# A change to a kernel

A Trainium2 kernel in raw Bass. Each change is traced through the code before it is run; then its result is given, and at the end why.

## The inputs

From the reference program:

~~~python
D_MODEL = 1024
BATCH = 1
SEQ = 256
DEPTH = 2
CHUNK = 64
N_MIXERS = 2
N_SSM_LAYERS = (DEPTH + N_MIXERS - 1) // N_MIXERS
N_ATTN_LAYERS = DEPTH // N_MIXERS
SSM_GROUP = 16
SSM_GROUPS = D_MODEL // SSM_GROUP
SSM_STATE = 64
DT_MIN = 1e-3
DT_MAX = 1e-1
DIFF_HEAD_DIM = 64
DIFF_HEADS = D_MODEL // (2 * DIFF_HEAD_DIM)
V_HEAD_DIM = 2 * DIFF_HEAD_DIM
ROPE_THETA = 10000.0
Q_BLOCK = 128
N_EXPERT_GROUPS = 4
EXPERTS_PER_GROUP = 8
TOP_K = 2
D_EXPERT = D_MODEL // 4
EPS = 1e-6
kernel_name = "hybrid_s5_diffattn_hiermoe_stream"
_drawn_inputs = setup_inputs
def setup_inputs(seed: int = 0) -> dict:
    key = jax.random.key(seed)
    ks = jax.random.split(key, 32)
    f32 = jnp.float32
    def nrm(k, shape, scale):
        return jax.random.normal(k, shape, f32) * scale
    NA, NB, L = N_SSM_LAYERS, N_ATTN_LAYERS, DEPTH
    G, P, HG = SSM_GROUPS, SSM_STATE, SSM_GROUP
    NG, NE, F = N_EXPERT_GROUPS, EXPERTS_PER_GROUP, D_EXPERT
    D = D_MODEL
    n_idx = jnp.arange(P, dtype=f32)
    return {
        'x': nrm(ks[0], (BATCH, SEQ, D), 1.0),
        'norm_mix_g': 1.0 + nrm(ks[1], (L, D), 0.02),
        'norm_ffn_g': 1.0 + nrm(ks[2], (L, D), 0.02),
        'final_norm_g': 1.0 + nrm(ks[3], (D,), 0.02),
        'ssm_w_in': nrm(ks[4], (NA, D, D), D ** -0.5),
        'ssm_lam_re': -0.5 + nrm(ks[5], (NA, G, P), 0.01),
        'ssm_lam_im': math.pi * n_idx + nrm(ks[6], (NA, G, P), 0.01),
        'ssm_log_dt': jax.random.uniform(ks[7], (NA, G), f32, math.log(DT_MIN), math.log(DT_MAX)),
        'ssm_b_re': nrm(ks[8], (NA, G, P, HG), (0.5 / HG) ** 0.5),
        'ssm_b_im': nrm(ks[9], (NA, G, P, HG), (0.5 / HG) ** 0.5),
        'ssm_c_re': nrm(ks[10], (NA, G, HG, P), (0.5 / P) ** 0.5),
        'ssm_c_im': nrm(ks[11], (NA, G, HG, P), (0.5 / P) ** 0.5),
        'ssm_d': nrm(ks[12], (NA, D), 1.0),
        'ssm_w_glu': nrm(ks[13], (NA, D, 2 * D), D ** -0.5),
        'attn_w_qkv': nrm(ks[14], (NB, D, 3 * D), D ** -0.5),
        'attn_lambda_q1': nrm(ks[15], (NB, DIFF_HEAD_DIM), 0.1),
        'attn_lambda_k1': nrm(ks[16], (NB, DIFF_HEAD_DIM), 0.1),
        'attn_lambda_q2': nrm(ks[17], (NB, DIFF_HEAD_DIM), 0.1),
        'attn_lambda_k2': nrm(ks[18], (NB, DIFF_HEAD_DIM), 0.1),
        'attn_subln_g': 1.0 + nrm(ks[19], (NB, V_HEAD_DIM), 0.02),
        'attn_w_o': nrm(ks[20], (NB, D, D), D ** -0.5),
        'moe_w_router_group': nrm(ks[21], (L, D, NG), D ** -0.5),
        'moe_b_router_group': nrm(ks[22], (L, NG), 0.01),
        'moe_w_router_expert': nrm(ks[23], (L, D, NG, NE), D ** -0.5),
        'moe_b_router_expert': nrm(ks[24], (L, NG, NE), 0.01),
        'moe_w_gate': nrm(ks[25], (L, NG, NE, D, F), D ** -0.5),
        'moe_w_up': nrm(ks[26], (L, NG, NE, D, F), D ** -0.5),
        'moe_w_down': nrm(ks[27], (L, NG, NE, F, D), F ** -0.5),
    }
def setup_inputs(seed=0):
    import zlib
    import numpy as np
    out = dict(_drawn_inputs(seed))
    spreads = {}
    factors = {'final_norm_g': 3.013, 'ssm_lam_re': 8.0, 'attn_subln_g': 3.108}
    for name, (base, spread) in spreads.items():
        noise = np.random.default_rng([zlib.crc32(name.encode()), seed]).standard_normal(out[name].shape)
        drawn = base * np.exp(spread * noise) if base else spread * noise
        out[name] = __import__('jax').numpy.asarray(drawn.astype(out[name].dtype))
    for name, factor in factors.items():
        out[name] = (out[name] * factor).astype(out[name].dtype)
    return out
~~~

## The kernel

This version passes the check below. Parts that the changes do not touch are left out, as marked.

~~~python
import math
from contextlib import ExitStack
import numpy as np
import concourse.bass as bass
from concourse import mybir
F32 = mybir.dt.float32
I32 = mybir.dt.int32
BF16 = mybir.dt.bfloat16
ALU = mybir.AluOpType
ACT = mybir.ActivationFunctionType
AX = mybir.AxisListType
P = 128
D = 1024
T = 256
TT = T // P
KD = D // P
EPS = 1e-6
SB = 4
M = T // SB
PAIRS = 32
PC = 32
OCT = 8
H = 8
DH = 64
CHUNK = 64
NG, NE, FE = 4, 8, 256
E = NG * NE
QE = 4
NQ = E // QE
SLOTS = 32
MAXPASS = T // SLOTS
UNIT = 4096
UNITS = 6
NO = -1.0e30
C_ID = 0
C_BEFORE = C_ID + P
C_ONES = C_BEFORE + P
C_SLOT = C_ONES + P
C_SKIP = C_SLOT + T + SLOTS
C_ROPE = C_SKIP + PC
C_STEP = C_ROPE + TT * 4 * 32
C_UPTO = C_STEP + NQ * 7
C_TURN = C_UPTO + 9 * 8
C_N = C_TURN + 1
def constants():
# ... lines 46 to 56 left out
    for tt in range(TT):
        c[:, C_ROPE + 128 * tt:C_ROPE + 128 * (tt + 1)] = rope[tt]
    c[:, C_STEP:C_STEP + NQ * 7] = np.tile(SLOTS * np.arange(1, 8), NQ)
# ... lines 60 to 62 left out
def spread(ap, axis, n):
    a = ap.unsqueeze(axis)
    shape = list(a.shape)
    shape[axis] = n
    return a.to_broadcast(shape)
def build(nc, a, out):
    with ExitStack() as ctx:
        ctx.enter_context(nc.allow_non_contiguous_dma(reason="short runs of the small parameters"))
        def sb(name, shape, dt=F32):
            return ctx.enter_context(nc.sbuf_tensor(name, shape, dt))
        def sem(name):
            return ctx.enter_context(nc.semaphore(name))
        ring = sb("ring", [P, UNITS, UNIT])
# ... lines 76 to 84 left out
        work = sb("work", [P, 18560])
        ps = ctx.enter_context(nc.psum_tensor("ps", [P, 8, 512], F32))
        ident = con[:, C_ID:C_ID + P]
        before = con[:, C_BEFORE:C_BEFORE + P]
        ones = con[:, C_ONES:C_ONES + P]
        def part(off, n):
            return work[:, off:off + n]
        Fw = part(0, 4096).rearrange("p (r c) -> p r c", r=PAIRS)
        W2 = part(4096, 8192).rearrange("p (i r c) -> p i r c", i=2, r=PAIRS)
        X = part(12288, 64 * M).rearrange("p (o i r m) -> p o i r m", o=PAIRS // OCT, i=2, r=OCT)
# ... lines 95 to 126 left out
        lam2 = work[0:32, 12352:13376].rearrange("p (n c) -> p n c", c=P)
        t3 = xr[:, 0, 0:4, :].rearrange("p k q -> p (k q)")
        t4 = xr[:, 0, 4:8, :].rearrange("p k q -> p (k q)")
        decay = ([pre[:, 6144 + 512 * n:6656 + 512 * n] for n in range(2)] +
                 [xr[:, 1, 4 * n:4 * n + 4, :].rearrange("p k q -> p (k q)") for n in range(2)])
        rot1, rot2 = pre[:, 4096:5120], pre[:, 11264:12288]
        sig = part(12288, 1024).rearrange("p (n c) -> p n c", n=2)
        o = 0
        xg = part(o, 1024).rearrange("p (k s) -> p k s", k=KD)
        o += 1024
        sel = part(o, 128).bitcast(BF16).rearrange("p (a s) -> p a s", a=TT)
        o += 128
        scw = part(o, 256).rearrange("p (a s) -> p a s", a=TT)
# ... lines 140 to 184 left out
        atT = gains[:, 0, :].rearrange("p (b n) -> p b n", b=2)
        groups = [(0, 0, 4, 4, 6, 7, 0), (0, 4, 4, 4, 6, 7, 0),
                  (1, 0, 2, 0, 4, 6, 0), (1, 2, 2, 2, 4, 6, 256), (1, 4, 2, 0, 4, 7, 0), (1, 6, 2, 2, 4, 7, 256)]
        exps = [8, 16, 20, 24, 28, 32]
        s_con, s_x, s_lam, s_bc, s_router, s_gain0, s_gain, s_att, s_wo = (
            sem(n) for n in ("con_in", "x_in", "lam_in", "bc_in", "router_in", "gain0_in", "gain_in", "att_in", "wo_in"))
        landed = [sem(f"landed{u}") for u in range(UNITS)]
        used = [sem(f"used{u}") for u in range(UNITS)]
        out_done = sem("out_done")
        dstep, pstep = sem("dve_steps"), sem("pool_steps")
        squares, var_ready, root_ready, normed = (sem(n) for n in ("squares", "var_ready", "root_ready", "normed"))
        hT_psum, hT_ready = sem("hT_psum"), sem("hT_ready")
        mixed = sem("mixed")
# ... lines 198 to 201 left out
        w1_ready, w2_ready, w1_turned, w1T_ready = (sem(n) for n in ("w1_ready", "w2_ready", "w1_turned", "w1T_ready"))
# ... lines 203 to 207 left out
        y_done, g_ready = sem("y_done"), sem("g_ready")
        glu_done, sig_ready, glu_prod = sem("glu_done"), sem("sig_ready"), sem("glu_prod")
        logits_turned, logits_kept = sem("logits_turned"), sem("logits_kept")
        logits_done, gate_sub, gate_exp, mask_ready, pos_done, cum_ready = (
            sem(n) for n in ("logits_done", "gate_sub", "gate_exp", "mask_ready", "pos_done", "cum_ready"))
# ... lines 213 to 215 left out
        gu_done, sil_ready, hid_ready, hid_turned, down_done, y_ready, scattered, x_added = (
            sem(n) for n in ("gu_done", "sil_ready", "hid_ready", "hid_turned", "down_done",
                             "y_ready", "scattered", "x_added"))
        qkv_done, qkv_kept, v_kept, qk_turned, qkT_ready = (
            sem(n) for n in ("qkv_done", "qkv_kept", "v_kept", "qk_turned", "qkT_ready"))
        lam_sum, lam_exp = sem("lam_sum"), sem("lam_exp")
        scores_done, peak_ready, exp_ready, att_ready, att_turned, attT_ready, av_done = (
            sem(n) for n in ("scores_done", "peak_ready", "exp_ready", "att_ready", "att_turned", "attT_ready", "av_done"))
        osq, ovar, oroot, o_ready, o_turned, oT_ready, wo_done = (
            sem(n) for n in ("osq", "ovar", "oroot", "o_ready", "o_turned", "oT_ready", "wo_done"))
        final_ready = sem("final_ready")
        win = [ring[:, u, :].rearrange("p (k n) -> p k n", k=KD) for u in range(UNITS)]
        gu = [ring[:, u, :].rearrange("p (e g k f) -> p e g k f", e=QE, g=2, k=2) for u in range(4)]
        dn = [ring[:, 4 + u, :].rearrange("p (e n) -> p e n", e=QE) for u in range(2)]
        def qround(l, q):
            return l * (NQ + 1) + 1 + q
        MOST = 2 * MAXPASS * NQ
        def passes_of(eng, l, q):
            return (eng.value_load(cum[l][0:1, bass.ds(q + NQ, 1)], min_val=0, max_val=MOST),
                    eng.value_load(cum[l][0:1, bass.ds(q, 1)], min_val=1, max_val=MAXPASS))
        def passes_through(eng, l):
            return eng.value_load(cum[l][0:1, 2 * NQ:2 * NQ + 1], min_val=0, max_val=MOST)
        def stack(copy, half, n):
            quad, j = n // 4, n % 4
            ups = ps[:, 2 * half:2 * half + 2, :].rearrange("p b n -> p (b n)").rearrange("p (c m s) -> p c m s", c=KD // 2, s=SB)
            dst = U4[32 * j:32 * j + 32, :, :].rearrange("p (c a) m -> p c a m", a=4)[:, 4 * half:4 * half + 4, quad, :]
            return copy(dst, ups[32 * quad:32 * quad + 32, :, :, SB - 1 - j])
        def table_of(o):
            pr = slice(OCT * o, OCT * o + OCT)
            high = lambda i: spread(turns8[:, i, :, pr].rearrange("p n r -> p r n"), 3, 8)
            low = lambda i: spread(turns[:, i, 0:8, pr].rearrange("p n r -> p r n"), 2, 8)
            place = lambda i: table[:, i, pr, :].rearrange("p r (h l) -> p r h l", h=8)
            return high, low, place
        block = ctx.enter_context(nc.Block())
        @block.sync
        def _(sp):
            sp.dma_start(x[:], a["x"].rearrange("b (a p) d -> p (b a) d", p=P)).then_inc(s_x, 16)
            sp.dma_start(con[:], a["con"]).then_inc(s_con, 16)
            def columns(u, w, c0, kp):
                src = w.rearrange("(p k) n -> p k n" if kp else "(k p) n -> p k n", k=KD)
                for half in range(2):
                    sp.dma_start(win[u][:, 4 * half:4 * half + 4, :],
                                 src[:, 4 * half:4 * half + 4, c0:c0 + 512]).then_inc(landed[u], 16)
            sp.dma_start(gains[:, 0, :], a["norm_mix_g"][0].partition_broadcast(P)).then_inc(s_gain0, 16)
            columns(0, a["ssm_w_in"][0], 0, True)
# ... lines 261 to 263 left out
            columns(1, a["ssm_w_in"][0], 512, True)
            for l in range(2):
                sp.dma_start(wr[:, l, :, 0:NG], a["moe_w_router_group"][l].rearrange("(p k) n -> p k n", k=KD)).then_inc(s_router, 16)
                sp.dma_start(wr[:, l, :, NG:], a["moe_w_router_expert"][l].rearrange("(p k) g e -> p k (g e)", k=KD)).then_inc(s_router, 16)
                sp.dma_start(rb[:, l, 0:NG], a["moe_b_router_group"][l].partition_broadcast(P)).then_inc(s_router, 16)
                sp.dma_start(rb[:, l, NG:], a["moe_b_router_expert"][l].rearrange("g e -> (g e)").partition_broadcast(P)).then_inc(s_router, 16)
            sp.wait_ge(v_done, 8)
            sp.wait_ge(w1T_ready, 16)
            sp.wait_ge(k_done, 4)
            columns(3, a["ssm_w_glu"][0], 512, False)
            sp.wait_ge(state, 3)
            sp.wait_ge(last_state, 1)
            for u in (2, 4, 5):
                columns(u, a["ssm_w_glu"][0], 512 * (u - 2), False)
            def quartet(l, q):
                def experts(name):
                    w = a[name][l].rearrange("g e r c -> (g e) (r c)")
                    return w[bass.ds(q * QE, QE), :]
                base = l + 1 + before_q
                for u in range(4):
                    sp.wait_ge(used[u], base)
                    for g, name in enumerate(("moe_w_gate", "moe_w_up")):
                        src = experts(name).rearrange("e (p n) -> p e n", p=P)[:, :, 512 * u:512 * u + 512]
                        sp.dma_start(gu[u][:, :, g, :, :].rearrange("p e k f -> p e (k f)"), src).then_inc(landed[u], 16)
                for u in range(2):
                    sp.wait_ge(used[4 + u], base)
                    src = experts("moe_w_down").rearrange("e (k p n) -> p k e n", k=2, p=P)
                    for half in range(2):
                        sp.dma_start(dn[u][:, 2 * half:2 * half + 2, :],
                                     src[:, u, 2 * half:2 * half + 2, :]).then_inc(landed[4 + u], 16)
            for l in range(2):
                before_q = 0 if l == 0 else total
                quartet(l, 0)
                if l == 0:
                    sp.wait_ge(g_ready, 64)
                    sp.wait_ge(mixed, 4)
                    sp.dma_start(wo, a["attn_w_o"][0].rearrange("(k p) n -> p k n", p=P)).then_inc(s_wo, 16)
                sp.wait_ge(cum_ready, l + 1)
                with sp.Fori(1, NQ) as q:
                    before_q, _ = passes_of(sp, l, q)
                    quartet(l, q)
                total = passes_through(sp, l)
                if l == 0:
                    for u in range(UNITS):
                        sp.wait_ge(used[u], total + 1)
                        columns(u, a["attn_w_qkv"][0], 512 * u, True)
            for tt in range(TT):
                sp.wait_ge(final_ready, tt + 1)
                sp.dma_start(out[0, tt * P:(tt + 1) * P, :], xr[:, tt, :, :].rearrange("p k q -> p (k q)")).then_inc(out_done, 16)
            sp.wait_ge(out_done, 32)
        @block.gpsimd
        def _(pool):
            def gain(i, src):
                pool.dma_start(gains[:, i % 2, :], src.partition_broadcast(P)).then_inc(s_gain, 16)
            def pool_link(ins, n):
                ins.then_inc(pstep, 1)
                pool.wait_ge(pstep, n)
# ... lines 321 to 332 left out
            for o in range(PAIRS // OCT):
# ... lines 334 to 336 left out
                for i in range(2):
                    pool.tensor_tensor(v4(t3), pw(0 if i == 0 else 2), cc(0), ALU.mult).then_inc(pstep, 1)
                    pool_link(pool.tensor_tensor(v4(t4), pw(1 if i == 0 else 0), cc(1), ALU.mult), n + 2)
                    for g in range(2):
# ... lines 341 to 359 left out
            for o in range(3):
# ... lines 361 to 370 left out
                pool.sem_inc(state, 1)
            pool.wait_ge(y_done, PAIRS)
            gain(1, a["norm_ffn_g"][0])
            def split(l):
                for i in range(2):
                    pool.wait_ge(part_ready, 3 * l + i + 1)
                    pool.tensor_tensor(xr[:], xr[:], parts[i], ALU.subtract).then_inc(rest_ready, 1)
            split(0)
            for i, g in ((2, a["norm_mix_g"][1]), (3, a["norm_ffn_g"][1]), (4, a["final_norm_g"])):
                pool.wait_ge(s_gain, 16 * (i - 1))
                pool.wait_ge(normed, 2 * (i - 1))
                if i == 4:
                    pool.wait_ge(mixed, 8)
                gain(i, g)
            split(1)
            pool.wait_ge(s_gain, 64)
        @block.scalar
        def _(act):
            def dma(dst, src, s):
                act.dma_start(dst, src).then_inc(s, 16)
            dma(lam[:, 0, :], a["ssm_lam_re"][0].rearrange("(r g) p -> r (g p)", g=2), s_lam)
            dma(lam[:, 1, :], a["ssm_lam_im"][0].rearrange("(r g) p -> r (g p)", g=2), s_lam)
            dma(small[0:32, 0:2], a["ssm_log_dt"][0].rearrange("(r g) -> r g", g=2), s_lam)
            dma(drep[0:8, :], a["ssm_d"][0].rearrange("(c p) -> c p", p=P), s_lam)
            def norm(i):
                for tt in range(TT):
                    act.activation(xr[:, tt, :, :].rearrange("p k q -> p (k q)"), x[:, tt, :], ACT.Square,
                                   accum_out=small[:, 8 + tt:9 + tt]).then_inc(squares, 1)
                act.wait_ge(var_ready, i + 1)
                act.activation(small[:, 12:14], small[:, 10:12], ACT.Sqrt).then_inc(root_ready, 1)
                if i < 4:
                    act.wait_ge(hT_psum, i + 1)
                    for b in range(4):
                        act.copy(hT[:, 2 * b:2 * b + 2, :].rearrange("p k t -> p (k t)"), ps[:, b, :]).then_inc(hT_ready, 1)
# ... lines 405 to 420 left out
            def first(o):
                for i in range(2):
                    for g in range(2):
                        h = slice(64 * g, 64 * g + 64)
                        act.copy(W1[h, i, :, 0, 16 * g:16 * g + 16], Bb[h, i, OCT * o:OCT * o + OCT, :]).then_inc(w1_first, 1)
            def own(half):
                act.wait_ge(k_ready, half + 1)
                for j in range(SB):
                    for r in range(4):
                        kps = ps[32 * r:32 * r + 32, 6 + half, :].rearrange("p (q n) -> p q n", q=KD // 2)
                        dst = Fw[32 * j:32 * j + 32, 16 * half:16 * half + 16, :].rearrange("p (q a) n -> p q a n", a=4)
                        act.copy(dst[:, :, r, 32 * (3 - j):P], kps[:, :, 0:32 * (j + 1)]).then_inc(f_ready, 1)
            act.wait_ge(u_done, 4)
            act.wait_ge(normed, 2)
# ... lines 435 to 455 left out
            for b in range(4):
                act.wait_ge(y_done, 8 * b + 8)
                for n in range(16):
                    quad, s = n // 4, n % 4
                    src = ps[32 * s:32 * s + 32, b, :].rearrange("p (c a m) -> p c a m", c=2, a=4)[:, :, quad, :]
                    dst = gT[32 * quad:32 * quad + 32, 2 * b:2 * b + 2, :].rearrange("p c (m s) -> p c m s", s=SB)[:, :, :, s]
                    act.activation(dst, src, ACT.Gelu_apprx_tanh).then_inc(g_ready, 1)
            for n in range(4):
                act.wait_ge(glu_done, n + 1)
                if n >= 1:
                    act.wait_ge(mixed, n)
                act.activation(sig[:, 0, :], ps[:, 5 + 2 * (n % 2), :], ACT.Sigmoid).then_inc(sig_ready, 1)
            def moe(l):
                act.wait_ge(logits_turned, l + 1)
                act.copy(lgT[0:NG + E, :], ps[0:NG + E, 4, 0:T]).then_inc(logits_kept, 1)
                act.copy(parts[0], xr[:]).then_inc(part_ready, 1)
                act.wait_ge(gate_sub, 2 * l + 1)
                act.activation(rt[:, 8:16], rt[:, 8:16], ACT.Exp).then_inc(gate_exp, 1)
                act.wait_ge(gate_sub, 2 * l + 2)
                act.activation(rt[:, 128:144], rt[:, 128:144], ACT.Exp).then_inc(gate_exp, 1)
                for i in range(2):
                    act.wait_ge(rest_ready, 2 * l + i + 1)
                    act.copy(parts[i + 1], xr[:]).then_inc(part_ready, 1)
                act.wait_ge(cum_ready, l + 1)
                with act.Fori(0, NQ) as q:
                    n0, passes = passes_of(act, l, q)
                    with act.Fori(0, passes) as p:
                        n = n0 + p
                        act.wait_ge(sw_turned, n + 1)
                        act.copy(kept[:, bass.ds(p, 1), 256:512].rearrange("p n c -> p (n c)"), ps[:, 3, 0:256]).then_inc(sw_ready, 1)
                        act.wait_ge(gathered, 2 * n + 2)
                        act.copy(xg[:, 4:8, :].rearrange("p k s -> p (k s)"), ps[:, 1, :]).then_inc(xg_ready, 1)
                        act.wait_ge(gu_done, n + 1)
                        act.activation(sil, ps[:, 2, 0:256], ACT.Silu).then_inc(sil_ready, 1)
                    with act.Fori(0, passes) as p:
                        n = n0 + p
                        act.wait_ge(sw_ready, n + 1)
                        act.wait_ge(scattered, 2 * n + 1)
                        act.copy(swT, kept[:, bass.ds(p, 1), 256:512].rearrange("p n c -> p (n c)")).then_inc(back_ready, 1)
                        act.wait_ge(down_done, n + 2)
                        act.copy(yy[:, 0:512], ps[:, 4, :]).then_inc(y_ready, 1)
                total = passes_through(act, l)
                act.wait_ge(x_added, 2 * total + 2)
# ... lines 499 to 507 left out
            def keep_v(tt):
                for c in range(4, 6):
                    act.wait_ge(qkv_done, 6 * tt + c + 1)
                    act.copy(vv[:, tt, 512 * c - 2048:512 * c - 1536], ps[:, c if tt == 0 else c % 2, :]).then_inc(v_kept, 1)
            def keep_qk(tt, c):
                act.wait_ge(qk_turned, 4 * tt + c + 1)
                act.copy(qk[:, 4 * c:4 * c + 4, tt * P:(tt + 1) * P],
                         ps[:, (6 if tt == 0 else 2) + c % 2, :].rearrange("p (h t) -> p h t", h=4)).then_inc(qkT_ready, 1)
# ... lines 516 to 528 left out
            def keep_att(g):
                act.wait_ge(att_turned, g + 1)
                if g >= 2:
                    act.wait_ge(av_done, g - 1)
                act.copy(atT[:, g % 2, :], ps[:, groups[g][4], :]).then_inc(attT_ready, 1)
            def keep_o(n):
                act.wait_ge(av_done, (1, 2, 4, 6)[n])
                act.copy(osb[n // 2][:, 512 * (n % 2):512 * (n % 2) + 512], ps[:, (7, 7, 6, 7)[n], :]).then_inc(osq, 1)
            def root_o(b):
                act.wait_ge(ovar, b + 1)
                act.activation(asm[:, 32 + 8 * b:40 + 8 * b], asm[:, 16 + 8 * b:24 + 8 * b], ACT.Sqrt).then_inc(oroot, 1)
            def keep_oT(b, c, bank):
                act.wait_ge(o_turned, 2 * b + c + 1)
                act.copy(oT[:, 4 * c:4 * c + 4, b * P:(b + 1) * P],
                         ps[:, bank, :].rearrange("p (h t) -> p h t", h=4)).then_inc(oT_ready, 1)
# ... lines 544 to 577 left out
        def _(dve):
            count = [0]
            def link(ins):
                count[0] += 1
                ins.then_inc(dstep, 1)
                dve.wait_ge(dstep, count[0])
# ... lines 584 to 603 left out
            L = lambda n: lam[:, n, :]
            V = lambda n: lam2[:, n, :]
# ... lines 606 to 610 left out
            MAGIC = 1.5 * 2.0 ** 23
# ... lines 612 to 619 left out
            PI_IN = 3.1415925
# ... lines 621 to 644 left out
            TP = ps[:, 6, 0:192].rearrange("p (n r) -> p n r", n=6)
# ... lines 646 to 658 left out
            def cmul(dst, n, v, w):
                s = [t1[:, 128 * k:128 * k + 32 * n].rearrange("p (n r) -> p n r", n=n) for k in range(4)]
                TTo(s[0], v(0), w(0), ALU.mult)
                TTo(s[1], v(1), w(1), ALU.mult)
                TTo(s[2], v(0), w(1), ALU.mult)
                link(TTo(s[3], v(1), w(0), ALU.mult))
                TTo(dst(0), s[0], s[1], ALU.subtract)
                link(TTo(dst(1), s[2], s[3], ALU.add))
            def powers(table, lo, n, by, base):
                cmul(lambda i: table[:, i, lo:lo + n, :], n,
                     lambda i: table[:, i, base:base + n, :], lambda i: spread(table[:, i, by, :], 1, n))
            def to_one(table, n):
                s = [t[:, 0:32 * n].rearrange("p (n r) -> p n r", n=n) for t in (t1, t2)]
                v = [table[:, i, 1:n + 1, :] for i in range(2)]
                TTo(s[0], v[0], v[0], ALU.mult)
                link(TTo(s[1], v[1], v[1], ALU.mult))
                link(TTo(s[0], s[0], s[1], ALU.add))
                link(TS(s[0], s[0], -0.5, 1.5, ALU.mult, ALU.add))
                TTo(v[0], v[0], s[0], ALU.mult)
                link(TTo(v[1], v[1], s[0], ALU.mult))
# ... lines 679 to 729 left out
            def tabulate(o):
                high, low, place = table_of(o)
                for i, op in enumerate((ALU.subtract, ALU.add)):
                    TTo(v8(t1), high(0), low(i), ALU.mult)
                    link(TTo(v8(t2), high(1), low(1 - i), ALU.mult))
                    link(TTo(place(i), v8(t1), v8(t2), op))
                dve.sem_inc(table_ready, 1)
# ... lines 737 to 770 left out
            def skips(half):
                dve.wait_ge(k_done, 2 * half + 2)
                taps = ps[:, 6 + half, :].rearrange("p (q n) -> p q n", q=KD // 2)[:, :, 0:PC]
                TTo(taps, taps, skip[:, 4 * half:4 * half + 4, :], ALU.add).then_inc(k_ready, 1)
# ... lines 775 to 788 left out
            def first_best(dst, v, n, best, tmp, least):
                link(RED(best, v, AX.X, ALU.max))
                link(TTo(tmp, v, spread(best, 2, n), ALU.is_equal))
                link(STT(tmp, tmp, -16.0, spread(con[:, C_SLOT:C_SLOT + n], 1, TT), ALU.mult, ALU.add))
                link(RED(least, tmp, AX.X, ALU.min))
                link(TTo(dst, tmp, spread(least, 2, n), ALU.is_equal))
            def moe(l):
# ... lines 796 to 861 left out
                def choose(q, p, builds):
                    for tt in range(TT):
                        TTo(sel4(sel)[:, tt], spread(slot1[:, tt, strip(q)], 2, SLOTS),
                            spread(con[:, slots(p)], 1, QE), ALU.is_equal).then_inc(sel_built, 1)
                    dve.wait_ge(sel_built, 2 * builds)
                    for tt in range(TT):
                        TTo(sel4(scw)[:, tt], sel4(sel)[:, tt],
                            spread(comb[:, tt, strip(q)], 2, SLOTS), ALU.mult).then_inc(sel_ready, 1)
# ... lines 870 to 872 left out
                with dve.Fori(0, NQ) as q:
                    n0, passes = passes_of(dve, l, q)
                    built = n0 + q + (NQ + 1) * l
                    with dve.Fori(0, passes) as p:
# ... lines 877 to 883 left out
                        dve.wait_ge(hid_turned, n + 1)
                        dve.tensor_copy(kept[:, bass.ds(p, 1), 0:256].rearrange("p n c -> p (n c)"), ps[:, 3, 256:512]).then_inc(hidT_kept, 1)
                    dve.wait_ge(hidT_kept, n0 + 2)
                    dve.wait_ge(down_done, n0 + 1)
                    dve.tensor_copy(hidT, kept[:, 0, 0:256]).then_inc(down_ready, 1)
                    dve.wait_ge(sel_ready, 2 * (built + passes) + 3)
                    choose(q + 1, 0, built + passes + 2)
                    with dve.Fori(0, passes) as p:
                        n = n0 + p
                        dve.wait_ge(down_done, n + 2)
                        dve.tensor_copy(yy[:, 512:1024], ps[:, 5, :]).then_inc(y_ready, 1)
                        dve.tensor_copy(hidT, kept[:, bass.ds(p + 1, 1), 0:256].rearrange("p n c -> p (n c)")).then_inc(down_ready, 1)
                        for tt in range(TT):
                            dve.wait_ge(scattered, 2 * n + 2 + tt)
# ... lines 898 to 911 left out
            def rotate(tt, c):
                cs = con[:, C_ROPE + 128 * tt:C_ROPE + 128 * tt + 64]
                sn = con[:, C_ROPE + 128 * tt + 64:C_ROPE + 128 * tt + 128]
                i = 4 * tt + c
                dve.wait_ge(qkv_done, 6 * tt + c + 1)
                if i:
                    dve.wait_ge(qkv_kept, i)
# ... lines 919 to 921 left out
                ra, rc = (v.rearrange("p (h n) -> p h n", h=8) for v in (rope1, rope2))
                TTo(ra, src, spread(cs, 1, 8), ALU.mult).then_inc(dstep, 1)
                TTo(rc[:, :, 0:32], src[:, :, 32:64], spread(sn[:, 0:32], 1, 8), ALU.mult).then_inc(dstep, 1)
                count[0] += 2
                link(TTo(rc[:, :, 32:64], src[:, :, 0:32], spread(sn[:, 32:64], 1, 8), ALU.mult))
                TTo(nat[:, c % 2, :], rope1, rope2, ALU.add).then_inc(qkv_kept, 1)
            def peak(g):
                b, _, heads, sbank, _, _, _ = groups[g]
                keys = P * (b + 1)
                row = soft_row[:, g % 2, :]
                dve.wait_ge(scores_done, g + 1)
                sv = ps[:, sbank:sbank + 2, :].rearrange("p j (h n) -> p j h n", h=heads)
                for j in range(2):
                    ins = dve.memset(sv[0:CHUNK, j, :, keys - CHUNK:keys], NO)
                link(ins)
                link(RED(row[:, 0:2 * heads].rearrange("p (j h) -> p j h", j=2), sv, AX.X, ALU.max))
                TS(row[:, 8:8 + 2 * heads], row[:, 0:2 * heads], -(DH ** -0.5), None, ALU.mult).then_inc(peak_ready, 1)
# ... lines 939 to 955 left out
            def norm_o(b):
                hv = osb[b].rearrange("p (h e) -> p h e", h=H)
                sqv = osq2.rearrange("p (h e) -> p h e", h=H)
                dve.wait_ge(osq, 2 * b + 2)
                dve.wait_ge(qkv_kept, 8)
                link(TTo(sqv, hv, hv, ALU.mult))
                link(RED(asm[:, 16 + 8 * b:24 + 8 * b], sqv, AX.X, ALU.add))
                TS(asm[:, 16 + 8 * b:24 + 8 * b], asm[:, 16 + 8 * b:24 + 8 * b], 1.0 / P, EPS, ALU.mult, ALU.add).then_inc(ovar, 1)
                dve.wait_ge(oroot, b + 1)
                link(dve.reciprocal(asm[:, 32 + 8 * b:40 + 8 * b], asm[:, 32 + 8 * b:40 + 8 * b]))
                link(TTo(hv, hv, spread(asm[:, 32 + 8 * b:40 + 8 * b], 2, P), ALU.mult))
                TTo(hv, hv, spread(subg, 1, H), ALU.mult).then_inc(o_ready, 1)
            def add_mix(n, bank):
                b, c = n // 2, n % 2
                dve.wait_ge(wo_done, n + 1)
                TTo(x[:, b, 512 * c:512 * c + 512], x[:, b, 512 * c:512 * c + 512], ps[:, bank, :], ALU.add).then_inc(mixed, 1)
            for c in range(4):
                rotate(0, c)
# ... lines 974 to 999 left out
        def _(pe):
            mm = pe.matmul
            def turn(i):
                pe.wait_ge(normed, 2 * i + 2)
                for k in range(KD):
                    for tt in range(TT):
                        ins = pe.transpose(ps[:, k // 2, 256 * (k % 2) + P * tt:256 * (k % 2) + P * tt + P], xr[:, tt, k, :], ident)
                ins.then_inc(hT_psum, 1)
# ... lines 1008 to 1011 left out
            for c in range(KD):
                if c % 4 == 0:
                    pe.wait_ge(landed[c // 4], 32)
                if c == 0:
                    pe.wait_ge(hT_ready, 4)
# ... lines 1017 to 1037 left out
            def taps(o):
                pe.wait_ge(w2_ready, o + 1)
                for r in range(OCT):
                    pair = OCT * o + r
                    q = slice(32 * (pair % 4), 32 * (pair % 4) + 32)
                    at0 = P * (pair // 4 % 4)
                    for lo, hi, tap in ((0, PC, Cb), (PC, P, W2)):
                        for i in range(2):
                            ins = mm(ps[q, 6 + pair // 16, at0 + lo:at0 + hi], W1[:, i, r, 0, :], tap[:, i, pair, 0:hi - lo],
                                     start=(i == 0), stop=(i == 1))
                ins.then_inc(k_done, 1)
            for o in range(PAIRS // OCT):
                pe.wait_ge(w1_first, 4 * o + 4)
                if o == 0:
                    pe.wait_ge(w1_ready, 1)
                taps(o)
                pe.wait_ge(w1_ready, o + 1)
                if o == 0:
                    pe.wait_ge(u4_ready, 32)
                else:
                    pe.wait_ge(w1T_ready, 4 * o)
                for i in range(2):
                    for r in range(OCT):
# ... lines 1061 to 1073 left out
            def y(pair):
                return ps[:, pair // 8, 64 * (pair % 8):64 * (pair % 8) + 64]
            for o in range(4):
                pe.wait_ge(f_ready, 16 if o < 2 else 32)
                for r in range(OCT * o, OCT * o + OCT):
                    mm(y(r), Fw[:, r, :], U4[:, r, :], start=(r % 8 == 0), stop=False, skip_group_check=True)
# ... lines 1080 to 1083 left out
                for r in range(OCT):
                    for i in range(2):
                        ins = mm(y(OCT * o + r), W2[:, i, OCT * o + r, :], X[:, o, i, r, :], start=False, stop=(i == 1),
                                 skip_group_check=True)
                    ins.then_inc(y_done, 1)
            for n in range(4):
                tt, c = n // 2, n % 2
                if n >= 2:
                    pe.wait_ge(mixed, n - 1)
                for half in range(2):
                    u = 2 + 2 * half + c
                    pe.wait_ge(landed[u], 32)
                    for k in range(KD):
                        if n == 0 and half == 0 and k % 2 == 0:
                            pe.wait_ge(g_ready, 8 * k + 16)
                        ins = mm(ps[:, 4 + 2 * (n % 2) + half, :], gT[:, k, tt * P:(tt + 1) * P], win[u][:, k, :],
                                 start=(k == 0), stop=(k == KD - 1))
                    if n >= 2:
                        if half == 0:
                            ins.then_inc(used[u], 1)
                ins.then_inc(glu_done, 1)
                if n == 3:
# ... lines 1106 to 1108 left out
            def moe(l):
# ... lines 1110 to 1120 left out
                mm(ps[:, 5, 160:192], before, msk[:, 1, :], start=True, stop=False)
                mm(ps[:, 5, 160:192], ones, msk[:, 0, :], start=False, stop=True)
                mm(ps[:, 5, 192:224], ones, msk[:, 0, :], start=True, stop=False)
                mm(ps[:, 5, 192:224], ones, msk[:, 1, :], start=False, stop=True).then_inc(pos_done, 1)
                pe.wait_ge(cum_ready, l + 1)
                pe.wait_ge(part_ready, 3 * l + 3)
                with pe.Fori(0, NQ) as q:
                    n0, passes = passes_of(pe, l, q)
                    rounds = (q + (qround(l, 0) + 1)) * 32
                    with pe.Fori(0, passes) as p:
                        n = n0 + p
                        pe.wait_ge(sel_ready, 2 * (n + q) + (2 * (NQ + 1) * l + 3))
                        pe.wait_ge(hidT_kept, n + 1)
                        for tt in range(TT):
                            ins = pe.transpose(ps[:, 3, P * tt:P * tt + P], scw[:, tt, :], ident)
                        ins.then_inc(sw_turned, 1)
# ... lines 1137 to 1145 left out
                        for k in range(KD):
                            if k % 2 == 0:
                                pe.wait_ge(landed[k // 2], rounds)
                            for e in range(QE):
                                s = slice(32 * e, 32 * e + 32)
                                ins = mm(ps[s, 2, :], xg[:, k, s], gu[k // 2][:, e, :, k % 2, :],
                                         start=(k == 0), stop=(k == KD - 1))
                            if k % 2 == 1 and k < KD - 1:
                                ins.then_inc(used[k // 2], 1)
                        ins.then_inc(gu_done, 1)
                        pe.wait_ge(gu_done, n + 1)
                        pe.wait_ge(hid_ready, n + 1)
                        pe.wait_ge(sw_ready, n + 1)
                        pe.transpose(ps[:, 3, 256:384], hid[:, 0:P], ident).then_inc(used[3], 1)
                        pe.transpose(ps[:, 3, 384:512], hid[:, P:2 * P], ident).then_inc(hid_turned, 1)
                    with pe.Fori(0, passes) as p:
                        n = n0 + p
                        pe.wait_ge(down_ready, n + 1 + (q + NQ * l))
                        pe.wait_ge(y_ready, 2 * n + 1)
                        for k in range(2):
                            pe.wait_ge(landed[4 + k], rounds)
                            for half in range(2):
                                for e in range(QE):
                                    s = slice(32 * e, 32 * e + 32)
                                    ins = mm(ps[s, 4 + half, :], hidT[:, P * k + 32 * e:P * k + 32 * e + 32],
                                             dn[k][:, e, 512 * half:512 * half + 512], start=(k == 0), stop=(k == 1))
                            if k == 0:
                                ins.then_inc(used[4], 1)
                        ins.then_inc(down_done, 1)
                        pe.wait_ge(back_ready, n + 1)
                        pe.wait_ge(y_ready, 2 * n + 3)
                        pe.wait_ge(x_added, 2 * n + 2)
                        for tt in range(TT):
                            for half in range(2):
                                ins = mm(ps[:, (6 if tt else 0) + half, :], swT[:, P * tt:P * tt + P],
                                         yy[:, 512 * half:512 * half + 512], start=True, stop=True)
                                if tt == 0 and half == 0:
                                    ins.then_inc(used[5], 1)
                            ins.then_inc(scattered, 1)
            turn(1)
            moe(0)
            turn(2)
            def project(tt, c):
                pe.wait_ge(landed[c], 32 * (NQ + 2))
                if tt:
                    if c in (0, 1):
                        pe.wait_ge(qkv_kept, 2)
                    elif c in (2, 3):
                        pe.wait_ge(qkv_kept, 3 + c)
                    else:
                        pe.wait_ge(qkv_kept, 3 + c)
                for k in range(KD):
                    ins = mm(ps[:, c if tt == 0 else c % 2, :], hT[:, k, tt * P:(tt + 1) * P], win[c][:, k, :],
                             start=(k == 0), stop=(k == KD - 1))
                ins.then_inc(qkv_done, 1)
            def turn_qk(tt, c):
                i = 4 * tt + c
                pe.wait_ge(qkv_kept, i + 1)
                if i in (2, 3, 6, 7):
                    pe.wait_ge(qkT_ready, i - 1)
                for h in range(4):
                    ins = pe.transpose(ps[:, (6 if tt == 0 else 2) + c % 2, P * h:P * h + P], nat[:, c % 2, P * h:P * h + P], ident)
                ins.then_inc(qk_turned, 1)
            def scores(g):
                b, h0, heads, sbank, _, _, _ = groups[g]
                keys = P * (b + 1)
                pe.wait_ge(qkT_ready, 4 * (b + 1))
                if g in (1, 4, 5):
                    pe.wait_ge(exp_ready, exps[0 if g == 1 else g - 2])
                for h in range(heads):
                    for j in range(2):
                        s = slice(64 * j, 64 * j + 64)
                        ins = mm(ps[:, sbank + j, keys * h:keys * h + keys], qk[s, h0 + h, b * P:(b + 1) * P],
                                 qk[s, 8 + h0 + h, 0:keys], start=True, stop=True)
                ins.then_inc(scores_done, 1)
            def turn_att(g):
                pe.wait_ge(att_ready, g + 1)
                if g:
                    pe.wait_ge(attT_ready, g)
                for n in range(4):
                    ins = pe.transpose(ps[:, groups[g][4], P * n:P * n + P], at[:, P * n:P * n + P], ident)
                ins.then_inc(att_turned, 1)
# ... lines 1228 to 1241 left out
            def turn_o(b, c, bank):
                pe.wait_ge(o_ready, b + 1)
                if b == 0 and c == 1:
                    pe.wait_ge(oT_ready, 1)
                for h in range(4):
                    ins = pe.transpose(ps[:, bank, P * h:P * h + P], osb[b][:, 512 * c + P * h:512 * c + P * h + P], ident)
                ins.then_inc(o_turned, 1)
            def out_proj(n, bank):
                b, c = n // 2, n % 2
                pe.wait_ge(s_wo, 16)
                pe.wait_ge(oT_ready, 2 * b + 2)
                if n:
                    pe.wait_ge(mixed, 4 + min(n, 2))
                for k in range(KD):
                    ins = mm(ps[:, bank, :], oT[:, k, b * P:(b + 1) * P], wo[:, k, 512 * c:512 * c + 512],
                             start=(k == 0), stop=(k == KD - 1))
                ins.then_inc(wo_done, 1)
            pe.wait_ge(hT_ready, 12)
            project(0, 0)
# ... lines 1261 to 1280 left out
            values(1)
            project(1, 3)
            turn_qk(1, 2)
            project(1, 4)
            turn_qk(1, 3)
            project(1, 5)
            pe.wait_ge(qkv_done, 12)
            for u in range(UNITS):
                pe.sem_inc(used[u], 1)
            pe.wait_ge(v_kept, 4)
            scores(2)
            scores(3)
            turn_att(2)
            turn_o(0, 0, 5)
            values(2)
# ... lines 1296 to 1312 left out
_INS = ['x', 'norm_mix_g', 'norm_ffn_g', 'final_norm_g', 'ssm_w_in', 'ssm_lam_re', 'ssm_lam_im', 'ssm_log_dt',
# ... lines 1314 to 1316 left out
def kernel(**inputs):
    import concourse.bacc as bacc
    from concourse.bass_utils import run_bass_kernel_spmd as run
    nc = bacc.Bacc("TRN2", target_bir_lowering=False, num_devices=1)
    arrays = {"in_con": constants()}
    for name in _INS:
        arrays["in_" + name] = np.ascontiguousarray(inputs[name])
    aps = {n[3:]: nc.dram_tensor(n, v.shape, mybir.dt.from_np(v.dtype), kind="ExternalInput").ap() for n, v in arrays.items()}
    out = nc.dram_tensor("out", (1, T, D), F32, kind="ExternalOutput").ap()
    build(nc, aps, out)
    return run(nc, [arrays], core_ids=[0]).results[0]["out"]
~~~

## The check

Each version is built for the chip and then run in the instruction-level simulator with its race detector on. The run must end, and the outputs must be finite and agree with the reference within bounds. A version can fail by a data race, a semaphore race, a deadlock, NaN or inf, wrong values, a read of memory that it has not written, or a refusal by the build. The simulator fills memory that was never written with NaN and refuses most reads of bytes that still belong to an earlier tile.

## Change 1, to the kernel above

~~~diff
--- before.py
+++ after.py
@@ -188,7 +188,7 @@
         exps = [8, 16, 20, 24, 28, 32]
         s_con, s_x, s_lam, s_bc, s_router, s_gain0, s_gain, s_att, s_wo = (
             sem(n) for n in ("con_in", "x_in", "lam_in", "bc_in", "router_in", "gain0_in", "gain_in", "att_in", "wo_in"))
-        landed = [sem(f"landed{u}") for u in range(UNITS)]
+        landed = [sem(f"landed{u}") for u in range(UNITS + 2)]
         used = [sem(f"used{u}") for u in range(UNITS)]
         out_done = sem("out_done")
         dstep, pstep = sem("dve_steps"), sem("pool_steps")
@@ -226,7 +226,11 @@
         final_ready = sem("final_ready")
         win = [ring[:, u, :].rearrange("p (k n) -> p k n", k=KD) for u in range(UNITS)]
         gu = [ring[:, u, :].rearrange("p (e g k f) -> p e g k f", e=QE, g=2, k=2) for u in range(4)]
-        dn = [ring[:, 4 + u, :].rearrange("p (e n) -> p e n", e=QE) for u in range(2)]
+        dn = [[v.rearrange("p (e n) -> p e n", e=QE) for v in place]
+              for place in ([ring[:, 4, :], ring[:, 5, :]], [part(10208, UNIT), part(10208 + UNIT, UNIT)])]
+        def down_at(l, odd):
+            place = 1 - (l + odd) % 2
+            return dn[place], landed[4 + 2 * place:6 + 2 * place], place
         def qround(l, q):
             return l * (NQ + 1) + 1 + q
         MOST = 2 * MAXPASS * NQ
@@ -267,6 +271,27 @@
                 sp.dma_start(wr[:, l, :, NG:], a["moe_w_router_expert"][l].rearrange("(p k) g e -> p k (g e)", k=KD)).then_inc(s_router, 16)
                 sp.dma_start(rb[:, l, 0:NG], a["moe_b_router_group"][l].partition_broadcast(P)).then_inc(s_router, 16)
                 sp.dma_start(rb[:, l, NG:], a["moe_b_router_expert"][l].rearrange("g e -> (g e)").partition_broadcast(P)).then_inc(s_router, 16)
+            def experts(name, l, q):
+                w = a[name][l].rearrange("g e r c -> (g e) (r c)")
+                return w[bass.ds(q * QE, QE), :]
+            def gate_up(l, q, u):
+                for g, name in enumerate(("moe_w_gate", "moe_w_up")):
+                    src = experts(name, l, q).rearrange("e (p n) -> p e n", p=P)[:, :, 512 * u:512 * u + 512]
+                    sp.dma_start(gu[u][:, :, g, :, :].rearrange("p e k f -> p e (k f)"), src).then_inc(landed[u], 16)
+            def down(l, q, odd, u):
+                dst, here, _ = down_at(l, odd)
+                src = experts("moe_w_down", l, q).rearrange("e (k p n) -> p k e n", k=2, p=P)
+                for half in range(2):
+                    sp.dma_start(dst[u][:, 2 * half:2 * half + 2, :],
+                                 src[:, u, 2 * half:2 * half + 2, :]).then_inc(here[u], 16)
+            def gate_ups(l, q):
+                before_q, _ = passes_of(sp, l, q)
+                for u in range(4):
+                    sp.wait_ge(used[u], 1 + before_q)
+                    gate_up(l, q, u)
+            for u in range(2):
+                sp.wait_ge(used[u], 1)
+                gate_up(0, 0, u)
             sp.wait_ge(v_done, 8)
             sp.wait_ge(w1T_ready, 16)
             sp.wait_ge(k_done, 4)
@@ -275,38 +300,46 @@
             sp.wait_ge(last_state, 1)
             for u in (2, 4, 5):
                 columns(u, a["ssm_w_glu"][0], 512 * (u - 2), False)
-            def quartet(l, q):
-                def experts(name):
-                    w = a[name][l].rearrange("g e r c -> (g e) (r c)")
-                    return w[bass.ds(q * QE, QE), :]
-                base = l + 1 + before_q
-                for u in range(4):
-                    sp.wait_ge(used[u], base)
-                    for g, name in enumerate(("moe_w_gate", "moe_w_up")):
-                        src = experts(name).rearrange("e (p n) -> p e n", p=P)[:, :, 512 * u:512 * u + 512]
-                        sp.dma_start(gu[u][:, :, g, :, :].rearrange("p e k f -> p e (k f)"), src).then_inc(landed[u], 16)
-                for u in range(2):
-                    sp.wait_ge(used[4 + u], base)
-                    src = experts("moe_w_down").rearrange("e (k p n) -> p k e n", k=2, p=P)
-                    for half in range(2):
-                        sp.dma_start(dn[u][:, 2 * half:2 * half + 2, :],
-                                     src[:, u, 2 * half:2 * half + 2, :]).then_inc(landed[4 + u], 16)
             for l in range(2):
-                before_q = 0 if l == 0 else total
-                quartet(l, 0)
                 if l == 0:
-                    sp.wait_ge(g_ready, 64)
-                    sp.wait_ge(mixed, 4)
+                    sp.wait_ge(y_done, PAIRS)
+                    for u in range(2):
+                        down(0, 0, 0, u)
+                    for u in range(2, 4):
+                        sp.wait_ge(used[u], 1)
+                        gate_up(0, 0, u)
+                    for u in range(2):
+                        sp.wait_ge(used[4 + u], 1)
+                        down(0, 1, 1, u)
+                else:
+                    for u in range(4):
+                        sp.wait_ge(qkv_done, 7 + u)
+                        gate_up(1, 0, u)
+                    for u in range(2):
+                        sp.wait_ge(qkv_done, 11 + u)
+                        down(1, 0, 0, u)
+                    sp.wait_ge(wo_done, 4)
+                    for u in range(2):
+                        down(1, 1, 1, u)
+                sp.wait_ge(cum_ready, l + 1)
+                gate_ups(l, 1)
+                with sp.Fori(1, NQ // 2) as h:
+                    for odd in range(2):
+                        q = 2 * h + odd
+                        through, _ = passes_of(sp, l, q - 1)
+                        sp.wait_ge(down_done, through + 1)
+                        for u in range(2):
+                            down(l, q, odd, u)
+                        gate_ups(l, q)
+                if l == 0:
+                    total = passes_through(sp, 0)
+                    for u in range(UNITS):
+                        if u < 4:
+                            sp.wait_ge(used[u], total + 1)
+                        elif u == 4:
+                            sp.wait_ge(down_done, total + 1)
+                        columns(u, a["attn_w_qkv"][0], 512 * u, True)
                     sp.dma_start(wo, a["attn_w_o"][0].rearrange("(k p) n -> p k n", p=P)).then_inc(s_wo, 16)
-                sp.wait_ge(cum_ready, l + 1)
-                with sp.Fori(1, NQ) as q:
-                    before_q, _ = passes_of(sp, l, q)
-                    quartet(l, q)
-                total = passes_through(sp, l)
-                if l == 0:
-                    for u in range(UNITS):
-                        sp.wait_ge(used[u], total + 1)
-                        columns(u, a["attn_w_qkv"][0], 512 * u, True)
             for tt in range(TT):
                 sp.wait_ge(final_ready, tt + 1)
                 sp.dma_start(out[0, tt * P:(tt + 1) * P, :], xr[:, tt, :, :].rearrange("p k q -> p (k q)")).then_inc(out_done, 16)
@@ -1124,9 +1157,13 @@
                 mm(ps[:, 5, 192:224], ones, msk[:, 1, :], start=False, stop=True).then_inc(pos_done, 1)
                 pe.wait_ge(cum_ready, l + 1)
                 pe.wait_ge(part_ready, 3 * l + 3)
-                with pe.Fori(0, NQ) as q:
+                with pe.Fori(0, NQ // 2) as h:
+                  for odd in range(2):
+                    q = 2 * h + odd
                     n0, passes = passes_of(pe, l, q)
                     rounds = (q + (qround(l, 0) + 1)) * 32
+                    dn_here, dn_landed, place = down_at(l, odd)
+                    dn_rounds = (h + (4 * l + 1 if place else 5 * l + 2)) * 32
                     with pe.Fori(0, passes) as p:
                         n = n0 + p
                         pe.wait_ge(sel_ready, 2 * (n + q) + (2 * (NQ + 1) * l + 3))
@@ -1163,14 +1200,12 @@
                         pe.wait_ge(down_ready, n + 1 + (q + NQ * l))
                         pe.wait_ge(y_ready, 2 * n + 1)
                         for k in range(2):
-                            pe.wait_ge(landed[4 + k], rounds)
+                            pe.wait_ge(dn_landed[k], dn_rounds)
                             for half in range(2):
                                 for e in range(QE):
                                     s = slice(32 * e, 32 * e + 32)
                                     ins = mm(ps[s, 4 + half, :], hidT[:, P * k + 32 * e:P * k + 32 * e + 32],
-                                             dn[k][:, e, 512 * half:512 * half + 512], start=(k == 0), stop=(k == 1))
-                            if k == 0:
-                                ins.then_inc(used[4], 1)
+                                             dn_here[k][:, e, 512 * half:512 * half + 512], start=(k == 0), stop=(k == 1))
                         ins.then_inc(down_done, 1)
                         pe.wait_ge(back_ready, n + 1)
                         pe.wait_ge(y_ready, 2 * n + 3)
@@ -1179,14 +1214,12 @@
                             for half in range(2):
                                 ins = mm(ps[:, (6 if tt else 0) + half, :], swT[:, P * tt:P * tt + P],
                                          yy[:, 512 * half:512 * half + 512], start=True, stop=True)
-                                if tt == 0 and half == 0:
-                                    ins.then_inc(used[5], 1)
                             ins.then_inc(scattered, 1)
             turn(1)
             moe(0)
             turn(2)
             def project(tt, c):
-                pe.wait_ge(landed[c], 32 * (NQ + 2))
+                pe.wait_ge(landed[c], 32 * (NQ + 2 if c < 4 else NQ // 2 + 2))
                 if tt:
                     if c in (0, 1):
                         pe.wait_ge(qkv_kept, 2)
@@ -1284,9 +1317,6 @@
             project(1, 4)
             turn_qk(1, 3)
             project(1, 5)
-            pe.wait_ge(qkv_done, 12)
-            for u in range(UNITS):
-                pe.sem_inc(used[u], 1)
             pe.wait_ge(v_kept, 4)
             scores(2)
             scores(3)
~~~

### Trace

Step 1. Hunks in order.
- `landed` grows from 6 to 8 semaphores.
- `dn` becomes two places: place 0 is `ring` units 4 and 5, and place 1 is `part(10208, UNIT)` and `part(14304, UNIT)` of `work`. `down_at` picks one.
- On SP, the helpers `gate_up`, `down` and `gate_ups` are added, and the first gate/up loads of units 0 and 1 move before the `v_done` wait.
- `quartet` is removed. The new schedule loads down weights ahead, with waits on `y_done`, `qkv_done`, `wo_done` and `down_done`. The `wo` load moves behind layer 0's MoE and loses its waits on `g_ready` and `mixed`.
- On PE, the quartet loop becomes `Fori(0, NQ // 2)` with `odd` unrolled, down matmuls read `dn_here`, and the `used[4]` and `used[5]` increments go.
- `project` uses new thresholds for c = 4 and 5.
- The six `pe.sem_inc(used[u], 1)` and the `qkv_done` 12 wait go.

Step 2. Bounds of place 1. It covers columns 10208 to 14304 and 14304 to 18400. `work` has 18560 columns, so it is inside. A `ring` unit is 4096 columns, and QE * 1024 = 4096, so the rearrange fits. No new allocation is made apart from two semaphores. The two tables together need no extra SBUF.

Step 3. Do the landed counts of the down weights agree? One `down(…, u)` issues two DMAs, giving 32. In layer 0, even q uses place 1 - 0 = 1. At h = 0, `dn_rounds` = (0 + 1) * 32 = 32, which is the first load of `landed[6]`. At h = 3 it is 128, the fourth load. Odd q uses place 0: `landed[4]` has 32 from the GLU columns, so q = 1 needs 64, and (0 + 2) * 32 = 64. At h = 3 this gives 160. The qkv columns then make 192, and `project` asks 32 * (4 + 2) = 192. In layer 1, even q uses place 0: the first load makes 224, and (0 + 7) * 32 = 224. Odd q uses place 1: 128 + 32 = 160, and (0 + 5) * 32 = 160. Counts agree at the first trips, the last trip and across layers.

Step 4. Gate/up counts. `landed[0]` has 32 from `ssm_w_in`. The first quartet makes 64, and `rounds` = (0 + 1 + 1) * 32 = 64. Layer 1 starts at (10 + 1) * 32 = 352. The loads by then are 1 + 8 + 1 + 1 = 11, also 352. For the release, `used[u]` is 1 before MoE and grows once per pass. `gate_ups` waits for 1 + before_q. In layer 1 the extra increment is gone and `l` is gone from the threshold as well, so these go together. The first layer-1 loads use `qkv_done` 7 + u instead, which is `project(1, u)`, provided the omitted order of projections keeps c ascending. This closes on the count as far as the printed lines go.

Step 5. Reloading down weights inside the SP loop. At h = 1, odd = 0, q = 2: `through` is the number of passes before quartet 1, so all of quartet 0's down matmuls lie before `down_done` = through + 1. The extra one matches the users, which wait `down_done, n0 + 1` before the first pass and `n + 2` after pass n. Place 1 in layer 0 was read by quartet 0, so the reload follows its readers. At q = 7, place 0 was read by quartet 5, and `through` counts passes before quartet 6. At layer 0's end, units 4 and 5 are refilled after `down_done` total + 1. `wo` follows that too.

Step 6. The early load of units 0 and 1 waits `used[0] >= 1` and `used[1] >= 1`. The increments that meet these stand in omitted lines, as does any scratch use of those units. Nothing is concluded here.

Step 7. Who owns columns 10208 to 18400 of `work` when `down(0, 0, 0, u)` is issued? The lines are:
`sp.wait_ge(y_done, PAIRS)`
`for u in range(2): down(0, 0, 0, u)`
The earlier owners include `W2` at 4096 to 12288 and `X` at 12288 to 16384. The last PE reads of both in the y phase carry `y_done`, and the Trainium skill says matmuls complete in program order, so `y_done` 32 closes those.

Step 8. Is another view of the range used later than `y_done` 32? `sig = part(12288, 1024)` covers 12288 to 13312. It lies wholly within `part(10208, 4096)`, the u = 0 destination. ACT writes it in the GLU:
`act.wait_ge(glu_done, n + 1)`
`act.activation(sig[:, 0, :], ps[:, 5 + 2 * (n % 2), :], ACT.Sigmoid).then_inc(sig_ready, 1)`
That happens for n = 0 to 3. Each `glu_done` comes after the GLU matmuls, which start after the y loop on PE and need `g_ready`, itself behind `y_done`. So all four writes to columns 12288 to 12800 come after the event that releases SP's DMA.

Step 9. Does anything else order the DMA and those writes? ACT's waits for them are `glu_done` and `mixed`. PE's GLU waits are `landed[2]` to `landed[5]`, `g_ready` and `mixed`. The new DMA increments `landed[6]`, which PE first asks for in the down matmuls of MoE. In the other direction, SP passes `y_done` and issues both place-1 loads before it looks at `used[2]`. Its later waits come after the issue and cannot hold it. No path exists either way.

Step 10. Would a wait have closed it in the old code? Work after the GLU was held by `sp.wait_ge(g_ready, 64)` and `sp.wait_ge(mixed, 4)` in front of the `wo` load. `mixed` 4 comes after the fourth GLU product. The new load into `work` has neither. Either the landed weights overwrite the sigmoid values before they are consumed, or the sigmoid overwrites down weights of quartet 0. The DMA moves 2 MiB for u = 0, which takes several microseconds, so it overlaps the GLU in time as well.

Step 11. Remaining places. `down(1, 1, 1, u)` waits `wo_done` 4, so `wo` reads are over if `wo` shares the range. Its address and the other MoE scratch offsets are in omitted lines. The PE waits on `landed[6]` and `landed[7]` are fed before `cum_ready`, so no cycle shows.

Step 12. Weighing. The counts of `landed`, `used` and `down_done` are consistent, and no hang is found. The fault met first is the DMA of layer 0's first down weights into columns 10208 to 14304, unordered with ACT's writes of `sig` at 12288 to 12800. It holds on every schedule, since no semaphore joins them. Wrong values would follow from the same overlap, but the race detector meets the pair first. The forecast is a data race.

Verdict before the run: it fails with a data race (chance of passing: 4 in 100).

### Result

The version failed with a data race.

~~~text
RaceCondition: Single-core race (core 0)
WRITE(work) without proper synchronization with prior op WRITE(work) that updates landed6 to 32, but this WRITE only waited on landed6 >= 0. The prior op is SDMA packets on HWDGE queue of SP (qSPDynamicHW) engines 0,1,2,3,4,5,6,7,8,9,10,11,12,13,14,15 (#32 on engine 0).
Prior Instruction I-92 :  SP DMACopy out=[dt.float32@work_set+12256:[[18560, 128], [1024, 2], [1, 1024]]] in=[dt.float32@in_moe_w_down_set+524288:[[1024, 128], [262144, 2], [1, 1024]]] queue=qSPDynamicHW mode=Copy oob_is_err=True cce_op=AluOpType.bypass single_packet=False ant_dge_precooked=True  update:S[landed6]+=16
Current Instruction I-1012 : ACT Activation wait:S[glu_done]>=1 out=[dt.float32@work_set+12288:[[18560, 128], [1, 512]]] in=[dt.float32@ps_set+2560:[[4096, 128], [1, 512]], 0, 1, 0] func=ActivationFunctionType.Sigmoid  update:S[sig_ready]++1
~~~

## Trying a fix

Steps 7 to 10 found this fault. I-92 is u = 0's second half at column 12256, raising `landed6`; I-1012 is the first Sigmoid writing 12288 to 12800. SP must wait for `mixed` 4, before either place-1 load, so that `sig` has been consumed.

~~~diff
--- before.py
+++ after.py
@@ -304,4 +304,5 @@
                 if l == 0:
                     sp.wait_ge(y_done, PAIRS)
+                    sp.wait_ge(mixed, 4)
                     for u in range(2):
                         down(0, 0, 0, u)
~~~

`mixed` 4 likely follows the last GLU use of `sig`, so both place-1 loads come after it. All GLU columns are issued earlier by SP, so the wait closes no cycle, and the counts on `landed` stay unchanged. The remaining risk is MoE or attention scratch in left-out lines that overlaps columns 10208 to 18400, a second race the first could hide. The old `wo` load also stood behind `mixed` 4, which supports a pass. Chance of passing: 83 in 100.

The patched version passed the check.

The run confirms that holding both first place-1 loads behind `mixed` 4 cures the race; nothing ran on a chip. That `mixed` 4 follows the last use of `sig` rests on a left-out line. The try's "before either place-1 load" is stricter than `sig` needs: `sig` ends at column 13312, so only u = 0's second half, columns 12256 to 14304, meets it, and u = 0's first half and u = 1 do not. `sp.wait_ge(y_done, PAIRS)` is now likely redundant. The patch gives up the loads' overlap with the GLU and holds the later loads in SP's order, of units 2 to 5, too; issuing units 2 and 3 first would free those two from the `mixed` wait (not run).

## Why change 1 failed

Before the change the down weights stayed in `ring`, so no `dn` load touched `sig`. A chip would likely be harmed (not run): the DMA page of the Trainium skill gives the completion semaphore as the ordering an author has, and here sigmoid values or quartet 0's down weights can be lost.

The trace in hindsight. Step 8 decided it, and steps 9 and 10 confirmed that no semaphore joins the two. One sentence of step 11 is too broad: only the first place-1 load pair of each layer is issued before `cum_ready`, while the later waits on `landed[6]` and `landed[7]` are met by loads that SP issues inside its loop, after `cum_ready`. The counts of steps 3 to 5 are unchanged in the patched version, and its pass supports them. Step 4's order of projections, step 6's early loads and step 11's `wo` address rested on left-out lines; the pass shows no checker fault there but does not show those lines.

To carry over. When a prefetch gains a second buffer carved from shared scratch, list every view over those columns and check that each one still used after the wait that releases the DMA is ordered with it; the last readers of `W2` and `X` were covered here, the later `sig` was not.
